# A change to a kernel

A Trainium2 kernel in raw Bass. Each change is traced through the code before it is run; then its result is given, and at the end why.

## The inputs

From the reference program:

~~~python
D_MODEL = 1024
BATCH = 1
SEQ = 256
DEPTH = 1
CHUNK = 64
SSM_INNER = 1024
SSM_HEAD_DIM = 64
SSM_HEADS = SSM_INNER // SSM_HEAD_DIM
SSM_GROUPS = 2
SSM_STATE = 128
SSM_CONV = 4
SSM_CONV_DIM = SSM_INNER + 2 * SSM_GROUPS * SSM_STATE
LRU_WIDTH = 1024
LRU_BLOCKS = 16
LRU_BLOCK = LRU_WIDTH // LRU_BLOCKS
LRU_CONV = 4
LRU_C = 8.0
FFN_DIM = 3072
FFN_CONV = 3
N_BRANCHES = 2
RMS_EPS = 1e-6
IN_SPLITS = (
    SSM_INNER,
    SSM_INNER + SSM_CONV_DIM,
    SSM_INNER + SSM_CONV_DIM + SSM_HEADS,
    SSM_INNER + SSM_CONV_DIM + SSM_HEADS + LRU_WIDTH,
    SSM_INNER + SSM_CONV_DIM + SSM_HEADS + 2 * LRU_WIDTH,
)
N_IN = SSM_INNER + SSM_CONV_DIM + SSM_HEADS + 2 * LRU_WIDTH + N_BRANCHES * D_MODEL
DEPTH_2 = 2
QBLOCK = 128
HEAD_DIM = 64
EPS = 1e-6
H_FOX = 8
H_CHK = 8
N_LEFT_CHUNKS = 8
BAND = (N_LEFT_CHUNKS + 1) * CHUNK
REL_CLIP = 256
N_REL = CHUNK - 1 + REL_CLIP + 1
FORGET_BIAS = 3.0
H_SB = 8
H_MLA = 8
Q_LORA = 384
KV_LORA = 256
NOPE_DIM = 64
ROPE_DIM = 32
def setup_inputs(seed=0):
    out = dict(first_inputs(seed))
    for name, value in second_inputs(seed + 1).items():
        if name != "x":
            out[name + "_2"] = value
    return out
def setup_inputs(seed=0):
    import zlib
    import numpy as np
    out = dict(_drawn_inputs(seed))
    spreads = {}
    factors = {'lru_br': 8.0,
     'lru_bi': 8.0,
     'gate_b': 7.972,
     'ffn_conv_b': 2.901,
     'norm_mix_2': 2.996,
     'rel_bias_2': 4.567,
     'q_norm_2': 8.0,
     'kv_norm_2': 8.0}
    for name, (base, spread) in spreads.items():
        noise = np.random.default_rng([zlib.crc32(name.encode()), seed]).standard_normal(out[name].shape)
        drawn = base * np.exp(spread * noise) if base else spread * noise
        out[name] = __import__('jax').numpy.asarray(drawn.astype(out[name].dtype))
    for name, factor in factors.items():
        out[name] = (out[name] * factor).astype(out[name].dtype)
    return out
~~~

## The kernel

This version passes the check below. Parts that the changes do not touch are left out, as marked.

~~~python
import concourse.bass as bass
import numpy as np
from concourse import mybir
P = 128
T = 256
TB = T // P
D = 1024
KD = D // P
EPS = 1e-6
NEG = -1.0e30
CHUNK = 64
SSM_TILES = 8
# ... lines 13 to 19 left out
Q_KT, KV_KT = 3, 2
R = 4
BLOCKS = 8
BANKS = 4
# ... lines 24 to 53 left out
FIRST, TILES, SLABS, LAST_UNIT = plan()
COUNT = {name: count for name, count, _ in LAYERS}
def columns():
    at, n = {}, 0
    for name, width in [
        ("mix_pre", 8), ("mix_post", 8), ("xbc_w", 48), ("xbc_b", 12), ("skip", 8), ("ssm_norm", 8), ("lx_w", 32),
        ("lx_b", 8), ("br", 8), ("bi", 8), ("lam", 8), ("gate_b", 16), ("ffn_pre", 8), ("ffn_post", 8),
        ("ffn_w", 3 * 48), ("ffn_b", 48), ("mix2", 16), ("mlp2", 16), ("final", 8), ("q_norm", 3), ("kv_norm", 2),
# ... lines 62 to 66 left out
COL, NCOL = columns()
# ... lines 68 to 71 left out
NORMS = [
    ("mix_pre", 8, 1 / D), ("ssm0", 4, 2 / D), ("ssm1", 4, 2 / D), ("mix_post", 8, 1 / D), ("ffn_pre", 8, 1 / D),
    ("ffn_post", 8, 1 / D), ("mix2_0", 8, 1 / D), ("mlp2_0", 8, 1 / D), ("mix2_1", 8, 1 / D),
    ("q_norm", Q_KT, 1 / (Q_KT * P)), ("kv_norm", KV_KT, 1 / (KV_KT * P)), ("mlp2_1", 8, 1 / D), ("final", 8, 1 / D),
]
NORM = {name: i for i, (name, _, _) in enumerate(NORMS)}
DIRECT = ("mix_pre", "ffn_pre", "mix2_0", "mlp2_0", "mlp2_1")
ADDS = [sum(n - 1 for name, n, _ in NORMS[:i] if name not in DIRECT) for i in range(len(NORMS) + 1)]
PARTS = [sum(n - 1 for name, n, _ in NORMS[:i] if name in DIRECT) for i in range(len(NORMS) + 1)]
SQ_SLOTS = 4
SQUARES = [sum(n for _, n, _ in NORMS[:i]) for i in range(len(NORMS) + 1)]
def build(nc, x_t, consts, positions, stream, lru_r, lru_i, rel, out_t):
    fp32, fp32r, bf16, i32 = mybir.dt.float32, mybir.dt.float32r, mybir.dt.bfloat16, mybir.dt.int32
    ALU, ACT = mybir.AluOpType, mybir.ActivationFunctionType
    sb = lambda name, *shape, dt=fp32: nc.alloc_sbuf_tensor(name, list(shape), dt)
    RAW = sb("weights_raw", P, R, BLOCKS * P)
    WH = sb("weights_hi", P, R, BLOCKS * P, dt=fp32r)
    WL = sb("weights_lo", P, R, BLOCKS * P, dt=fp32r)
    C = sb("consts", P, NCOL)
    X = sb("residual", P, KD, T)
    HH, HL = (sb(f"hidden_{part}", P, KD, T, dt=fp32r) for part in ("hi", "lo"))
# ... lines 93 to 99 stand in the diff
    keep_incl = sb("keep_incl", P, S3, dt=bf16)
    keep_strict = sb("keep_strict", P, S3, dt=bf16)
    neg_strict = sb("neg_strict", P, S3, dt=bf16)
    neg_causal = sb("neg_causal", P, S3, dt=bf16)
    neg_chunk = sb("neg_chunk", P, S3, dt=bf16)
    neg_tri = sb("neg_tri", P, P)
    neg_one = sb("neg_one", P, P)
    S = sb("scores", P, 2, S3)
    M = sb("weights", P, 2, S3)
    PT = sb("weights_turned", P, 2, S3)
    ST = sb("stats", P, 2, 8)
    POS = sb("positions_sb", P, T, dt=i32)
    EPSC = sb("eps_column", P, 1)
    a = lambda lo, n: A[:, lo:lo + n, :]
    flat = lambda lo, n: A[:, lo:lo + n, :].rearrange("p a t -> p (a t)")
    XS, BC, XC, GATE, ZS, G = a(0, 8), a(8, 4), a(12, 8), a(20, 8), a(28, 8), a(36, 8)
    CBM = flat(8, 3).rearrange("p (g n) -> p g n", g=2)
    XDT = flat(44, 8).rearrange("p (b h d) -> p b h d", b=TB, d=64)
# ... lines 118 to 126 left out
    V = flat(16, 4).rearrange("p (b n) -> p b n", b=TB)
    Q2, K2 = a(20, 4), a(24, 4)
    V2 = flat(28, 4).rearrange("p (b n) -> p b n", b=TB)
    AQ, BK = a(32, 4), a(36, 4)
# ... lines 131 to 134 left out
    RT = a(0, 4)
    DT, ACS = sb("dt_steps", 16, T), sb("a_cumsum", 16, T)
    NEGA = sb("neg_a", 16, 1)
    COLS = sb("dt_columns", P, TB, 2, SSM_HEADS)
    LSP = sb("lru_softplus", P, 6, KD)
    HB = sb("half_biases", P, 32)
# ... lines 141 to 146 stand in the diff
    consts_in, blk_in, bias_in, pos_in = sems("consts_in blk_in bias_in pos_in")
    x_in = sems("x_in0 x_in1")
    tables, blk_zero, bias_ready = sems("tables blk_zero bias_ready")
    unit, = sems("unit_done")
# ... lines 151 to 157 stand in the diff
    sp_in, sp_exp, dt_ready, nega, acs_ready = sems("softplus_in softplus_exp dt_ready neg_a acs_ready")
    colt, cols_ready, xst, xdt_ready, cbt, cbm_ready = sems("colt cols_ready xs_turned xdt_ready cb_done cbm_ready")
    bcast, seg_ready, decay_ready, m_ready, y_mm = sems("acs_broadcast seg_ready decay_ready m_ready y_mm")
    ys_ready, yg_ready, yn_ready, ya_hi, ya_ready = sems("ys_ready yg_ready yn_ready ya_hi ya_ready")
    lam_ready, half_bias, rg_mm, rg_ready, ag_ready, th_ready = sems("lam_ready half_bias rg_mm rg_ready ag_ready th_ready")
    m2_ready, ix_ready, mult_ready, bx_ready, scanned = sems("m2_ready ix_ready mult_ready bx_ready scanned")
    y_normed, = sems("y_normed")
    yb32, yb_hi, yb_ready, mg32, mg_hi, mg_ready = sems("yb_float32 yb_hi yb_ready merged_float32 merged_hi merged_ready")
    gelu_done, f32_ready, f_hi, f_ready = sems("gelu_done f_float32 f_hi f_ready")
    relu_done, zs_ready = sems("relu_done zs_ready")
    cum_ready, dtile_zero, dtile_in = sems("cum_ready dtile_zero dtile_in")
    s_mm, s_max, s_bias, p_exp, p_norm, pt_mm = sems("scores_done scores_max exp_bias weights_exp weights_normed turned")
    pt_ready, pv_mm, o_hi, o_ready = sems("turned_out pv_done heads_hi heads_out")
    z_abs, z_exp, z_ln, lm_ready, arg_mm, arg_ready, a_exp = sems("z_abs z_exp z_ln lm_ready arg_mm arg_ready a_exp")
    ang_ready, sin_ready, trig_ready, kcopy = sems("ang_ready sin_ready trig_ready kcopy")
    out_ready, stored = sems("out_ready stored")
    FREE, counts = {}, {x_ready: 2 * KD}
    def frees(layer, s):
        for n in range(COUNT[layer]):
            counts[s] = counts.get(s, 0) + 1
            FREE[FIRST[layer] + n] = (s, counts[s])
# ... lines 179 to 185 stand in the diff
                     ("c_q c_kv q_sb k_sb v_sb k_rope", evac), ("q_mla", dve_take), ("k_mla v_mla", evac),
                     ("cd_out_a cd_out_b", x_ready), ("mlp_up1a", evac), ("mlp_down1a", x_ready), ("mlp_up1b", evac),
# ... lines 188 to 195 stand in the diff
        return C[:, COL[name]:COL[name] + n]
    def dyn(i):
        return slice(i, i + 1) if isinstance(i, int) else bass.ds(i, 1)
    def tile_bank(layer, n):
        return bank[(FIRST[layer] + n) % BANKS]
    def unit_of(layer, n):
        return TILES[FIRST[layer] + n][1]
    def slab_of(layer, n):
        return TILES[FIRST[layer] + n][0][-1][0]
    def square_used(q):
        i = max(i for i in range(len(NORMS)) if SQUARES[i] <= q)
        name, n, _ = NORMS[i]
        k = q - SQUARES[i]
        if name not in DIRECT:
            return added, ADDS[i] + max(k, 1)
        return (ms_ready, i + 1) if k == n - 1 else (ms_part, PARTS[i] + k + 1)
    ALL_TABLES = 22
    block = nc.Block()
    with block:
# ... lines 215 to 242 left out
                sp.wait_ge(lo_ready[i % R], i // R)
                sp.dma_start(RAW[:, i % R, :], stream[i]).then_inc(slab_in[i % R], 16)
            for k in range(KD):
                sp.wait_ge(out_ready, k + 1)
                sp.dma_start(out_t[:, k, :], Y[:, k, :]).then_inc(stored, 16)
            sp.wait_ge(stored, 16 * KD)
# ... lines 249 to 256 stand in the diff
            for dst, src in ((BLKR, lru_r), (BLKI, lru_i)):
# ... lines 258 to 270 stand in the diff
                    part = tile[:, d * P:d * P + P]
                    pool.affine_select(out=part, in_=part, compare_op=ALU.is_ge, fill=fill, base=base,
                                       pattern=[[colm, P]], channel_multiplier=row).then_inc(tables, 1)
            for d in (0, 2):
                part = neg_chunk[:, d * P + CHUNK:d * P + P]
                pool.affine_select(out=part, in_=part, compare_op=ALU.is_ge, fill=NEG, base=-CHUNK,
                                   pattern=[[0, CHUNK]], channel_multiplier=1).then_inc(tables, 1)
            pool.affine_select(out=neg_tri[:, :], in_=neg_tri[:, :], compare_op=ALU.is_ge, fill=0.0, base=0,
                               pattern=[[-1, P]], channel_multiplier=1).then_inc(tables, 1)
# ... lines 280 to 292 left out
            through("proj_ssm")
# ... lines 294 to 296 left out
            for n in range(KD):
                ahead("g1", n)
# ... lines 299 to 304 left out
            for n in range(KD):
                ahead("proj_lru", n)
                pool.wait_ge(dve_take, taken("proj_lru", n))
                pool.tensor_tensor(MG[:, n, :], MG[:, n, :], HT[:, n % 4, :], ALU.add).then_inc(mg32, 1)
            through("mix_out")
# ... lines 310 to 328 left out
            for base in (0, 64):
                pool.memset(AQ[base:base + 2], 1.0).then_inc(dtile_zero, 1)
                pool.memset(BK[base:base + 2], 1.0).then_inc(dtile_zero, 1)
# ... lines 332 to 336 left out
        def _(pe):
            def block_products(out, slot, blk, hi, lo, first, last, half=None):
                cols = slice(blk * P, blk * P + P)
                for n, (w, x) in enumerate(((WH, hi), (WH, lo), (WL, hi))):
                    w = w[:, slot, cols]
                    lhs, rhs = (w, x) if half is None else (x[:, half * P:half * P + P], w)
                    mm = pe.matmul(out, lhs, rhs, start=(first and n == 0), stop=(last and n == 2))
                return mm
            def dense_tile(t, hi, lo, token_major=False, ready=None):
                pieces, _, depth = TILES[t]
                b = bank[t % BANKS]
                if t >= BANKS:
                    pe.wait_ge(*FREE[t - BANKS])
                halves = range(TB) if token_major else (None,)
                assert not token_major or len(pieces) == 1
                for slab, blocks in pieces:
                    pe.wait_ge(lo_ready[slab % R], slab // R + 1)
                    for half in halves:
                        out = b[:, 0:T] if half is None else b[:, half * P:half * P + P]
                        for blk, k in blocks:
                            if ready:
                                pe.wait_ge(ready[0], ready[1] + k + 1)
                            mm = block_products(out, slab % R, blk, hi[:, k, :], lo[:, k, :], k == 0, k == depth - 1, half)
                    mm.then_inc(unit, 1)
            in_front = set()
            def front(name, hi, lo, ready, count=3):
                tiles = range(FIRST[name], FIRST[name] + count)
                in_front.update(tiles)
                for t in tiles:
                    if t >= BANKS:
                        pe.wait_ge(*FREE[t - BANKS])
                for k in range(KD):
                    pe.wait_ge(ready[0], ready[1] + k + 1)
                    for t in tiles:
# ... lines 371 to 373 left out
                        mm = block_products(bank[t % BANKS][:, 0:T], slab % R, blocks[k][0], hi[:, k, :], lo[:, k, :], k == 0, k == KD - 1)
                        if k == KD - 1:
                            mm.then_inc(unit, 1)
            def layer(name, hi, lo, hooks=None, ready=None, **kw):
                for n in range(COUNT[name]):
                    if FIRST[name] + n not in in_front:
                        dense_tile(FIRST[name] + n, hi, lo, ready=ready if n == 0 else None, **kw)
                    if hooks and n in hooks:
                        hooks[n]()
            def loop_layer(name, hi, lo, per, ready=None):
                t0, depth = FIRST[name], TILES[FIRST[name]][2]
# ... lines 385 to 387 left out
                own, first_taken = FREE[t0]
# ... lines 389 to 393 left out
                with pe.Fori(1, COUNT[name] // per) as it:
                    for j in range(per):
                        pe.wait_ge(own, it * per + (first_taken + j - BANKS))
                        for s in range(slabs):
                            slab = s0 + j * slabs + s
                            pe.wait_ge(lo_ready[slab % R], it * (per * slabs // R) + (slab // R + 1))
                            for blk in range(BLOCKS):
                                k = s * BLOCKS + blk
# ... lines 402 to 421 stand in the diff
            def dt_columns():
                pe.wait_ge(acs_ready, 1)
                pe.wait_ge(tables, ALL_TABLES)
                for b in range(TB):
                    for n, src in enumerate((ACS, DT)):
                        mm = pe.matmul(N5[:, (2 * b + n) * 16:(2 * b + n) * 16 + 16], src[:, b * P:b * P + P],
                                       ident[0:16, 0:16], start=True, stop=True)
                mm.then_inc(colt, 1)
            def cb():
                pe.wait_ge(act_in, XBC_TILES)
                for g in range(2):
                    b, bt, ct = (N6, N7)[g], BC[:, g, :], BC[:, 2 + g, :]
                    pe.matmul(b[:, 0:T], bt[:, 0:P], ct, start=True, stop=True)
                    pe.matmul(b[:, T:S3], bt[:, P:T], ct[:, P:T], start=True, stop=True).then_inc(cbt, 1)
            def turn_xs(b):
# ... lines 437 to 439 left out
                for j in range(SSM_TILES):
                    mm = pe.transpose((N6, N7)[j // 4][:, (j % 4) * P:(j % 4) * P + P], XS[:, j, b * P:b * P + P], ident[:, :])
                    if j % 4 == 3:
                        mm.then_inc(xst, 1)
            def lru_gates(j):
                if j == 0:
                    pe.wait_ge(blk_in, 64)
                    pe.wait_ge(conv, XBC_TILES + KD)
# ... lines 448 to 452 left out
            def head_bcast(h):
                if h >= 1:
                    pe.wait_ge(seg_ready, h)
                pe.matmul(N4[:, 0:T], ident[0:16, h:h + 1].to_broadcast([16, P]), ACS[:, :],
                          start=True, stop=True).then_inc(bcast, 1)
            def head_y(h):
# ... lines 459 to 461 left out
                b, rows = (N6, N7)[h // 2 % 2], slice(64 * (h % 2), 64 * (h % 2) + 64)
# ... lines 463 to 469 left out
            layer("ly", HH, HL, {0: dt_columns, 1: cb, 3: lambda: turn_xs(0), 5: lambda: turn_xs(1)})
            pe.wait_ge(cols_ready, 1)
            pe.wait_ge(xdt_ready, 4)
            layer("lx", HH, HL, {n: (lambda n=n: heads(n)) for n in range(8)})
            layer("z", HH, HL, {n: (lambda n=n: heads(n + 8)) for n in range(8)})
            def after_g0(n):
# ... lines 476 to 484 stand in the diff
            layer("g1", HH, HL)
            layer("proj_lru", FH[:, 8:16, :], FL[:, 8:16, :], ready=(yb_ready, 0))
            layer("mix_out", FH, FL, ready=(mg_ready, 0))
            mean_square("mix_post")
            mean_square("ffn_pre")
            front("ffn_up_a", HH, HL, (h_ready, 8))
            loop_layer("ffn_up_a", HH, HL, 8)
            loop_layer("ffn_down_a", FH, FL, 4, (f_ready, 0))
            loop_layer("ffn_up_b", HH, HL, 8)
            loop_layer("ffn_down_b", FH, FL, 8, (f_ready, F_TILES))
            mean_square("ffn_post")
            mean_square("mix2_0")
            front("fa", HH, HL, (h_ready, 16))
            layer("q_fox", HH, HL)
            layer("k_fox", HH, HL)
            layer("v_fox", HH, HL, token_major=True)
            def score_head(kind, n, h, q, k):
                if n >= 2:
                    pe.wait_ge(s_max, 2 * (n - 1))
                b = (N4, N5)[n % 2]
                rows = slice(64 * (h % 2), 64 * (h % 2) + 64)
                for qb, lo, cols in ((0, 0, P), (1, P, T)):
                    if kind == "mla":
                        mm = pe.matmul(b[:, lo:lo + cols], q[:, h, qb * P:qb * P + P], k[:, h, 0:cols], start=True, stop=True)
                        continue
                    mm = pe.matmul(b[:, lo:lo + cols], q[rows, h // 2, qb * P:qb * P + P], k[rows, h // 2, 0:cols],
                                   start=True, stop=(kind != "fox"))
                    if kind == "fox":
                        mm = pe.matmul(b[:, lo:lo + cols], AQ[rows, h // 2, qb * P:qb * P + P], BK[rows, h // 2, 0:cols],
                                       start=False, stop=True)
                mm.then_inc(s_mm, 1)
            def turn_head(n):
# ... lines 517 to 519 left out
                for c in range(3):
                    mm = pe.transpose(N6[:, c * P:c * P + P], M[:, n % 2, c * P:c * P + P], ident[:, :])
                mm.then_inc(pt_mm, 1)
            def weigh_head(n, h, v, w, w_ready, count):
# ... lines 524 to 528 left out
                pe.matmul(N7[rows, 0:T], v[:, 0, c], w[:, 0:T], start=True, stop=False)
                pe.matmul(N7[rows, P:T], v[:, 1, c], w[:, T:S3], start=False, stop=True).then_inc(pv_mm, 1)
# ... lines 531 to 538 left out
            def softmax_over(name, ready, kind, n0, o0, q, k, v):
                score_head(kind, n0, 0, q, k)
                for i in range(HEADS + 2):
                    if i + 1 < HEADS:
                        score_head(kind, n0 + i + 1, i + 1, q, k)
                    if i < COUNT[name]:
                        dense_tile(FIRST[name] + i, FH, FL, ready=ready if i == 0 else None)
# ... lines 546 to 550 left out
            def fox(i):
                if i == 0:
                    pe.wait_ge(evac, taken("v_fox", 3))
                    pe.wait_ge(dtile_in, 32 * HEADS)
                softmax_step(i, "fox", 0, 0, Q, K, V)
            layer("q_chk", HH, HL, {n: (lambda n=n: fox(n)) for n in range(4)})
            layer("k_chk", HH, HL, {n: (lambda n=n: fox(n + 4)) for n in range(4)})
            layer("v_chk", HH, HL, {n: (lambda n=n: fox(n + 8)) for n in range(2)}, token_major=True)
            pe.wait_ge(evac, taken("v_chk", 3))
            softmax_over("ab_out_a", (o_ready, 0), "chk", 8, 8, Q2, K2, V2)
            layer("ab_out_b", FH[:, 4:8, :], FL[:, 4:8, :], ready=(o_ready, 4))
            mean_square("mlp2_0")
            def mlp(which, h0, f0):
                front(f"mlp_up{which}a", HH, HL, (h_ready, h0))
                loop_layer(f"mlp_up{which}a", HH, HL, 4)
                loop_layer(f"mlp_down{which}a", FH, FL, 4, (f_ready, f0))
                loop_layer(f"mlp_up{which}b", HH, HL, 4)
                loop_layer(f"mlp_down{which}b", FH, FL, 4, (f_ready, f0 + F_TILES))
            mlp(0, 24, FFN_PAIRS)
# ... lines 570 to 576 stand in the diff
                if h >= 2:
                    pe.wait_ge(arg_ready, h - 1)
                b = (N5, N6)[h % 2]
                rows = slice(64 * (h % 2), 64 * (h % 2) + 64)
                pe.matmul(b[:, 0:T], K2[rows, h // 2, 0:P], Q2[rows, h // 2, :], start=True, stop=False, skip_group_check=True)
                pe.matmul(b[:, T:S3], K2[rows, h // 2, P:T], Q2[rows, h // 2, P:T], start=False, stop=False,
                          skip_group_check=True).then_inc(s_mm, 1)
            def sb_suffix(h):
                pe.wait_ge(lm_ready, 2 * (h + 1))
                b, lm = (N5, N6)[h % 2], S[:, h % 2, :]
                pe.matmul(b[:, 0:T], neg_tri[:, :], lm[:, 0:T], start=False, stop=False, skip_group_check=True)
                pe.matmul(b[:, P:T], neg_one[:, :], lm[:, T:S3], start=False, stop=False, skip_group_check=True)
                pe.matmul(b[:, T:S3], neg_tri[:, :], lm[:, T:S3], start=False, stop=True,
                          skip_group_check=True).then_inc(arg_mm, 1)
            def stick(i):
                if i == 0:
                    pe.wait_ge(evac, taken("v_sb", 3))
# ... lines 594 to 600 left out
            layer("k_rope", HH, HL, {n: (lambda n=n: stick(n)) for n in range(2)})
            layer("q_mla", HH, HL, {n: (lambda n=n: stick(n + 2)) for n in range(HEADS)}, ready=(h_ready, 40))
            layer("k_mla", HH[:, Q_KT:, :], HL[:, Q_KT:, :], ready=(h_ready, 40 + Q_KT))
            layer("v_mla", HH[:, Q_KT:, :], HL[:, Q_KT:, :], token_major=True)
            pe.wait_ge(evac, taken("v_mla", 3))
            pe.wait_ge(dve_take, taken("q_mla", HEADS - 1))
            pe.wait_ge(kcopy, 1)
            softmax_over("cd_out_a", (o_ready, 8), "mla", 16, 24, Q, K, V)
            layer("cd_out_b", FH[:, 4:8, :], FL[:, 4:8, :], ready=(o_ready, 12))
            mean_square("mlp2_1")
            mlp(1, 45, FFN_PAIRS + MLP_TILES)
            mean_square("final")
        @block.scalar
        def _(act):
# ... lines 615 to 623 left out
                    rounded[0] += 1
            def square(name, k, src):
                i = NORM[name]
                if SQUARES[i] + k >= SQ_SLOTS:
                    act.wait_ge(*square_used(SQUARES[i] + k - SQ_SLOTS))
                act.activation(SQ[:, (SQUARES[i] + k) % SQ_SLOTS, :], src, ACT.Square).then_inc(squared, 1)
# ... lines 630 to 636 stand in the diff
            def round_next():
                round_slab(rounded[0])
                rounded[0] += 1
            def round_hidden(base, last_reader=None, n=KD, src=HT, between=()):
                if last_reader:
                    act.wait_ge(unit, unit_of(last_reader, COUNT[last_reader] - 1))
                for k in range(n):
                    act.wait_ge(h32, base + k + 1)
                    act.activation(HH[:, k, :], src[:, k % src.shape[1], :], ACT.Copy).then_inc(h_hi, 1)
# ... lines 646 to 654 left out
            for k in range(KD):
                if k % 4 == 0:
                    act.wait_ge(x_in[k // 4], 16)
                square("mix_pre", k, X[:, k, :])
            act.wait_ge(tables, 2)
# ... lines 660 to 667 left out
            def tap(name, n, out):
                act.activation(out, tile(name, n), ACT.Identity, bias=col(name + "_b", n),
                               scale=col(name + "_w", 4 * n + 3)).then_inc(conv0, 1)
            def silu(n):
                act.wait_ge(conv, n + 1)
# ... lines 673 to 681 left out
            for n in range(KD):
                ahead("ly", n)
                act.activation(GATE[:, n, :], tile("ly", n), ACT.Gelu_apprx_tanh).then_inc(evac, 1)
# ... lines 685 to 691 left out
            for n in range(KD):
                ahead("z", n)
                act.activation(ZS[:, n, :], tile("z", n), ACT.Tanh, scale=0.5).then_inc(zs_ready, 1)
                decay(8 + n)
            act.wait_ge(half_bias, 3)
            def round_ya(k):
                act.wait_ge(yn_ready, k + 1)
                act.activation(FH[:, k, :], YS[:, k, :], ACT.Copy).then_inc(ya_hi, 1)
            for n in range(KD):
                ahead("g0", n)
                if n in (4, 5):
                    std(("ssm0", "ssm1")[n - 4])
                act.activation(G[:, n, :], tile("g0", n), ACT.Tanh, bias=HB[:, n:n + 1], scale=0.5).then_inc(evac, 1)
                if n == 0:
                    act.wait_ge(ys_ready, SSM_TILES)
                if n in (1, 2):
                    for k in range(4):
                        act.wait_ge(yg_ready, 4 * (n - 1) + k + 1)
                        square(("ssm0", "ssm1")[n - 1], k, YS[:, 4 * (n - 1) + k, :])
                act.wait_ge(rg_mm, n + 1)
                act.activation(TH[:, n, :], N5[:, 0:T], ACT.Tanh, bias=HB[:, 16 + n:17 + n], scale=0.5).then_inc(rg_ready, 1)
                act.activation(IG[:, n, :], N5[:, T:2 * T], ACT.Tanh, bias=HB[:, 24 + n:25 + n], scale=0.5).then_inc(rg_ready, 1)
# ... lines 714 to 717 left out
            for n in range(KD):
                ahead("proj_ssm", n)
                act.wait_ge(rg_ready, 2 * n + 1)
                act.activation(AG[:, n, :], TH[:, n, :], ACT.Exp, bias=LSP[:, 4, n:n + 1], scale=LSP[:, 4, n:n + 1]).then_inc(ag_ready, 1)
                act.activation(TH[:, n, :], TH[:, n, :], ACT.Tanh, bias=LSP[:, 3, n:n + 1], scale=LSP[:, 3, n:n + 1]).then_inc(th_ready, 1)
# ... lines 723 to 725 left out
            for n in range(KD):
                ahead("g1", n)
                act.wait_ge(dve_take, taken("proj_ssm", n))
                act.activation(G[:, n, :], tile("g1", n), ACT.Tanh, bias=HB[:, 8 + n:9 + n], scale=0.5).then_inc(evac, 1)
                if n == 0:
                    for j in range(KD):
                        act.wait_ge(m2_ready, j + 1)
                        act.activation(TH[:, j, :], TH[:, j, :], ACT.Sqrt, scale=0.25).then_inc(mult_ready, 1)
# ... lines 734 to 737 left out
            def round_merged(k):
                act.wait_ge(mg32, k + 1)
                act.activation(FH[:, k, :], MG[:, k, :], ACT.Copy, scale=0.5).then_inc(mg_hi, 1)
            for n in range(KD):
                ahead("proj_lru", n)
                act.wait_ge(unit, unit_of("proj_lru", n))
                round_merged(n)
            act.preload_act_table_set("sqrt_and_others")
# ... lines 746 to 753 stand in the diff
                residual_square("ffn_pre", k, k + 1)
            std("ffn_pre")
            round_hidden(8, "g1")
            c0 = taken("ffn_up_a")
            def ffn_turn(name, p0, it, first_turn, slab0):
                u0, turn = unit_of(name, 0), (0 if first_turn else it)
                for j in range(2):
                    p = it * 2 + (p0 + j)
                    for half in range(2):
# ... lines 763 to 768 left out
                        act.activation(CV[:, 2 * j + half, :], b[:, 0:T], ACT.Identity,
                                       bias=C[:, dyn(at + COL["ffn_b"])], scale=C[:, dyn(at * 3 + (COL["ffn_w"] + 2))]).then_inc(conv0, 1)
# ... lines 771 to 773 left out
                    act.wait_ge(conv, p * 2 + c0)
# ... lines 775 to 784 left out
            ffn_up("ffn_up_a", 0, ("ffn_down_a", 0))
            for n in range(KD):
                ahead("ffn_down_a", n)
                act.activation(Y[:, n, :], tile("ffn_down_a", n), ACT.Copy).then_inc(evac, 1)
            ffn_up("ffn_up_b", F_TILES, ("ffn_down_b", 0))
            act.preload_act_table_set("sqrt_and_others")
            for n in range(KD):
                ahead("ffn_down_b", n)
                act.wait_ge(y_sum, n + 1)
                square("ffn_post", n, Y[:, n, :])
# ... lines 795 to 800 left out
            def evac_tile(name, n, out, scale=1.0, rows=slice(0, P)):
                ahead(name, n)
                act.activation(out[rows, n, :], tile(name, n)[rows, :], ACT.Copy, scale=scale).then_inc(evac, 1)
            def evac_v(name, n, v):
                ahead(name, n)
                src = tile(name, n).rearrange("p (b n) -> p b n", b=TB)
                act.activation(v[:, :, n * P:n * P + P], src, ACT.Copy).then_inc(evac, 1)
            def out_pair(pair):
                act.wait_ge(pv_mm, 2 * pair + 2)
                act.activation(FH[:, pair % 8, :], N7[:, 0:T], ACT.Copy).then_inc(o_hi, 1)
            def softmax_step(i, n0, o0, scale):
                if i >= 4 and i % 2 == 0:
                    out_pair((o0 + i - 4) // 2)
                if i < HEADS:
                    n = n0 + i
                    act.wait_ge(s_bias, n + 1)
                    for qb, (lo, cols) in enumerate(((0, P), (P, T))):
                        act.activation(S[:, n % 2, lo:lo + cols], S[:, n % 2, lo:lo + cols], ACT.Exp,
                                       bias=ST[:, n % 2, 2 + qb:3 + qb], scale=scale,
# ... lines 820 to 863 left out
            def mlp_up(name, f0):
                slab0, u0, e0 = rounded[0], unit_of(name, 0), taken(name)
                def relu(it, j, turn):
# ... lines 867 to 869 left out
                    act.activation(RT[:, j, :], tile_bank(name, j)[:, 0:T], ACT.Relu).then_inc(evac, 1)
                def round_square(it, j):
                    act.wait_ge(evac, it * 4 + (e0 + j))
# ... lines 873 to 888 left out
            for n in range(Q_KT):
                evac_tile("c_q", n, LAT)
                act.wait_ge(evac, taken("c_q", n))
                square("q_norm", n, LAT[:, n, :])
            for n in range(KV_KT):
                evac_tile("c_kv", n, LAT[:, Q_KT:, :])
                act.wait_ge(evac, taken("c_kv", n))
# ... lines 896 to 899 left out
                evac_tile("q_sb", n, Q2, 0.125)
            for n in range(4):
                evac_tile("k_sb", n, K2)
# ... lines 903 to 905 left out
            def stick_step(i):
                if i < HEADS:
# ... lines 908 to 913 left out
                    act.activation(s, s, ACT.Exp, scale=-1.0).then_inc(z_exp, 1)
                    act.wait_ge(z_exp, i + 1)
                    act.activation(s, s, ACT.Ln, bias=1.0).then_inc(z_ln, 1)
# ... lines 917 to 921 left out
            for n in range(2):
                evac_tile("k_rope", n, KR)
                stick_step(n)
                if n == 1:
                    round_hidden(40, "k_rope", n=Q_KT + KV_KT, src=LAT)
# ... lines 927 to 942 left out
        def _(dve):
# ... lines 944 to 959 left out
            def add_square(name, k):
                i = NORM[name]
                if k == 0 or name in DIRECT:
                    return
                sq = lambda n: SQ[:, (SQUARES[i] + n) % SQ_SLOTS, :]
                dve.wait_ge(squared, SQUARES[i] + k + 1)
                if k == 1:
                    if i:
                        dve.wait_ge(ms_ready, i)
                    tt(ACC[:, :], sq(0), sq(1), ALU.add).then_inc(added, 1)
# ... lines 970 to 981 stand in the diff
            def split_next():
                split_slab(split[0])
                split[0] += 1
            def pre_norm(name, base, c=None, at=0, between=()):
                r = rstd(name)
                for k in range(KD):
                    stt(out=HT[:, k % 4, :], in0=X[:, k, :], scalar=col(c or name, at + k), in1=r, op0=ALU.mult, op1=ALU.mult).then_inc(h32, 1)
                    if k >= 1:
                        low_hidden(k - 1, base, HT)
                    if k in between:
                        split_next()
                low_hidden(KD - 1, base, HT)
            def softplus(part, i, v, src, bias, scale, t, out, s, bank_taken=None):
                e, p, q = t[1], t[0], t[2]
                if part == 0:
                    first = ts(v, src, scale, bias, ALU.mult, ALU.add)
# ... lines 998 to 1023 left out
            def dt_part(part):
# ... lines 1025 to 1028 left out
                if part == 2:
# ... lines 1030 to 1032 left out
                    dve.wait_ge(tables, ALL_TABLES)
                    dve.tensor_tensor_scan(ACS[:, :], ones[rows, :], SP[rows, 4, :], 0.0, ALU.mult, ALU.add).then_inc(acs_ready, 1)
            dt_part(0)
            started = [0]
            def taps(name, n, out, k=4):
# ... lines 1038 to 1045 left out
                last.then_inc(conv, 1)
# ... lines 1047 to 1060 left out
            def turned_xs(b):
                for half in range(2):
                    dve.wait_ge(xst, 2 * b + half + 1)
                    hs = slice(8 * half, 8 * half + 8)
                    tt(XDT[:, b, hs, :], (N6, N7)[half][:, :].rearrange("p (h d) -> p h d", d=64),
                       COLS[:, b, 1, hs].unsqueeze(2).to_broadcast([P, 8, 64]), ALU.mult).then_inc(xdt_ready, 1)
            for n in range(KD):
# ... lines 1068 to 1072 left out
                if n == 1:
                    dve.wait_ge(cbt, 2)
                    for g in range(2):
                        tt(CBM[:, g, :], (N6, N7)[g][:, 0:S3], keep_incl[:, :], ALU.mult).then_inc(cbm_ready, 1)
                if n in (3, 5):
                    turned_xs((n - 3) // 2)
            def decay_args(h):
                dve.wait_ge(bcast, h + 1)
                ts(S[:, h % 2, 0:T], N4[:, 0:T], COLS[:, 0, 0, h:h + 1], 0.0, ALU.subtract, ALU.min)
                ts(S[:, h % 2, T:S3], N4[:, P:T], COLS[:, 1, 0, h:h + 1], 0.0, ALU.subtract, ALU.min).then_inc(seg_ready, 1)
# ... lines 1083 to 1087 left out
            def skip(j):
                dve.wait_ge(y_mm, 2 * j + 2)
                stt(out=YS[:, j, :], in0=XS[:, j, :], scalar=col("skip", j), in1=(N6, N7)[j % 2][:, 0:T],
                    op0=ALU.mult, op1=ALU.add).then_inc(ys_ready, 1)
            def gate_y(j):
                dve.wait_ge(ys_ready, j + 1)
                dve.wait_ge(dve_take, taken("z", j))
# ... lines 1095 to 1102 left out
            for n in range(KD):
                ahead("z", n)
                dve.wait_ge(zs_ready, n + 1)
                stt(out=ZS[:, n, :], in0=ZS[:, n, :], scalar=1.0, in1=tile_bank("z", n)[:, 0:T], op0=ALU.add, op1=ALU.mult).then_inc(dve_take, 1)
# ... lines 1107 to 1117 left out
                less(FL[:, k, :], YS[:, k, :], FH[:, k, :]).then_inc(ya_ready, 1)
            for n in range(KD):
                ahead("g0", n)
                if n == 0:
                    skip(7)
                    gate_y(7)
                if n in (1, 3):
# ... lines 1125 to 1132 stand in the diff
                if n in (6, 7):
                    for k in range(4):
                        low_ya(4 * (n - 6) + k)
            recurrence_in(KD - 1)
            for n in range(KD):
                ahead("proj_ssm", n)
# ... lines 1139 to 1142 left out
                dve.wait_ge(unit, unit_of("proj_ssm", n))
                dve.wait_ge(evac, taken("g0", n))
                stt(out=MG[:, n, :], in0=G[:, n, :], scalar=1.0, in1=tile_bank("proj_ssm", n)[:, 0:T], op0=ALU.add, op1=ALU.mult).then_inc(dve_take, 1)
# ... lines 1146 to 1151 left out
            for n in range(KD):
                ahead("g1", n)
# ... lines 1154 to 1163 left out
            for n in range(KD):
                ahead("proj_lru", n)
                dve.wait_ge(unit, unit_of("proj_lru", n))
                dve.wait_ge(evac, taken("g1", n))
                stt(out=HT[:, n % 4, :], in0=G[:, n, :], scalar=1.0, in1=tile_bank("proj_lru", n)[:, 0:T], op0=ALU.add, op1=ALU.mult).then_inc(dve_take, 1)
                if n >= 1:
                    low_merged(n - 1)
            low_merged(KD - 1)
            def post_norm(name):
                r = rstd(name)
                for k in range(KD):
                    stt(out=Y[:, k, :], in0=Y[:, k, :], scalar=col(name, k), in1=r, op0=ALU.mult, op1=ALU.mult).then_inc(y_normed, 1)
# ... lines 1176 to 1181 stand in the diff
            first_start, first_conv = started[0], taken("ffn_up_a") - 1
            def low_inner(k, j, count):
                dve.wait_ge(f_hi, count)
                less(FL[:, dyn(k), :], CV[:, 2 * j, :], FH[:, dyn(k), :]).then_inc(f_ready, 1)
            def ffn_turn(name, p0, it, first_turn, slab0):
                turn = 0 if first_turn else it
                for j in range(2):
                    p = it * 2 + (p0 + j)
                    for half in range(2):
# ... lines 1191 to 1199 left out
                        last.then_inc(conv, 1)
# ... lines 1201 to 1203 left out
                    dve.wait_ge(conv, p * 2 + (first_conv + 2))
# ... lines 1205 to 1213 left out
            ffn_up("ffn_up_a", 0, ("ffn_down_a", 0))
# ... lines 1215 to 1217 left out
            for n in range(KD):
                ahead("ffn_down_b", n)
                dve.wait_ge(evac, taken("ffn_down_a", n))
# ... lines 1221 to 1227 left out
            def forget_part(part):
# ... lines 1229 to 1233 left out
                if part == 2:
                    dve.wait_ge(cum_ready, 2)
                    dve.tensor_tensor_scan(NCUM, ones[rows, :], SP[rows, 4, :], 0.0, ALU.mult, ALU.add).then_inc(cum_ready, 1)
# ... lines 1237 to 1240 left out
            def out_pair(pair):
                dve.wait_ge(o_hi, pair + 1)
                less(FL[:, pair % 8, :], N7[:, 0:T], FH[:, pair % 8, :]).then_inc(o_ready, 1)
            def scores_max(kind, i, n0, scale):
# ... lines 1245 to 1252 left out
                for qb, (lo, cols) in enumerate(((0, P), (P, T))):
                    dve.tensor_tensor_reduce(out=S[:, n % 2, lo:lo + cols], in0=b[:, lo:lo + cols], in1=add[:, lo:lo + cols],
                                             scale=1.0, scalar=-3.0e38, op0=ALU.add, op1=ALU.max,
                                             accum_out=ST[:, n % 2, qb:qb + 1]).then_inc(s_max, 1)
                dve.wait_ge(s_max, 2 * (n + 1))
                ts(ST[:, n % 2, 2:4], ST[:, n % 2, 0:2], -scale, None, ALU.mult).then_inc(s_bias, 1)
# ... lines 1259 to 1303 left out
            def mlp_up(name, f0):
                slab0 = split[0]
                with dve.Fori(0, F_TILES // 4) as it:
                    for j in range(4):
                        split_slab(slab0 + j, it, R)
                        dve.wait_ge(evac, it * 4 + (taken(name) + j))
# ... lines 1310 to 1339 left out
            dve.wait_ge(trig_ready, 2)
            dve.tensor_copy(TQ[64:96, :], COS[64:96, :]).then_inc(trig_ready, 1)
            dve.tensor_copy(TQ[96:P, :], SIN[96:P, :]).then_inc(trig_ready, 1)
            add_residual("mlp_down0b", "mix2_1")
            pre_norm("mix2_1", 32, "mix2", KD)
            for n in range(Q_KT):
# ... lines 1346 to 1352 stand in the diff
                ahead("c_kv", n)
            for n in range(4):
# ... lines 1355 to 1366 stand in the diff
                    dve.wait_ge(arg_mm, h + 1)
                    if h >= 2:
                        dve.wait_ge(pv_mm, 16 + h - 1)
                    tt(M[:, h % 2, :], b[:, 0:S3], neg_strict[:, :], ALU.add).then_inc(arg_ready, 1)
                if i < HEADS:
                    h, b, s = i, (N5, N6)[i % 2], S[:, i % 2, :]
# ... lines 1373 to 1375 left out
                    tt(s, s, keep_strict[:, :], ALU.mult).then_inc(lm_ready, 1)
# ... lines 1377 to 1381 left out
            for k in range(Q_KT + KV_KT):
                low_hidden(k, 40, LAT)
            for n in range(HEADS):
                ahead("q_mla", n)
                dve.wait_ge(unit, unit_of("q_mla", n))
                tt(Q[:, n, :], tile_bank("q_mla", n)[:, 0:T], TQ, ALU.mult).then_inc(dve_take, 1)
                stick_step(n + 2)
            stick_step(HEADS + 2)
            dve.wait_ge(evac, taken("k_rope", 1))
# ... lines 1391 to 1394 left out
            dve.tensor_copy(K[hi, :, :], KF[hi, :].unsqueeze(1).to_broadcast([64, HEADS, T])).then_inc(kcopy, 1)
# ... lines 1396 to 1406 left out
            r = rstd("final")
# ... lines 1408 to 1500 left out
~~~

## The check

Each version is built for the chip and then run in the instruction-level simulator with its race detector on. The run must end, and the outputs must be finite and agree with the reference within bounds. A version can fail by a data race, a semaphore race, a deadlock, NaN or inf, wrong values, a read of memory that it has not written, or a refusal by the build. The simulator fills memory that was never written with NaN and refuses most reads of bytes that still belong to an earlier tile.

## Change 1, to the kernel above

~~~diff
--- before.py
+++ after.py
@@ -93,7 +93,7 @@
     FH, FL = (sb(f"inner_{part}", P, F_TILES, T, dt=fp32r) for part in ("hi", "lo"))
     SQ = sb("squares", P, SQ_SLOTS, T)
     ACC = sb("square_sum", P, T)
-    RS = sb("rstd", P, 3, T)
+    RS = sb("rstd_columns", P, 3, TB)
     A = sb("arena", P, 72, T)
     ident = sb("ident", P, P)
     ones = sb("ones", P, T)
@@ -141,6 +141,7 @@
     NB = sb("neg_b_forget", HEADS, 1)
     bank = [nc.alloc_psum_tensor(f"bank{i}", [P, 512], fp32) for i in range(8)]
     N4, N5, N6, N7 = bank[4:]
+    SPREAD = N4[:, T:2 * T]
     def sems(names):
         return [nc.alloc_semaphore(name) for name in names.split()]
     slab_in = [nc.alloc_semaphore(f"slab_in{s}") for s in range(R)]
@@ -151,7 +152,7 @@
     hi_ready, = sems("weights_hi_ready")
     lo_ready = [nc.alloc_semaphore(f"weights_lo_ready{s}") for s in range(R)]
     squared, added, ms_part, ms_ready = sems("squared squares_added ms_part ms_ready")
-    std_ready, rstd_ready = sems("std_ready rstd_ready")
+    std_ready, rstd_ready, spread = sems("std_ready rstd_ready rstd_spread")
     h32, h_hi, h_ready, x_ready, step = sems("h_float32 h_hi h_ready x_ready dve_step")
     evac, conv, conv0, act_in, dve_take, y_evac = sems("evac conv_done conv_started act_in_place dve_take y_evac")
     tap_done, u_taken, y_sum = sems("tap_done u_taken y_sum")
@@ -179,7 +180,7 @@
     def taken(layer, n=0):
         return FREE[FIRST[layer] + n][1]
     for names, s in [("dt", u_taken), ("xbc", conv), ("ly", evac), ("lx", conv), ("z", dve_take), ("g0", evac),
-                     ("proj_ssm", dve_take), ("g1", evac), ("proj_lru", dve_take), ("ffn_up_a", conv),
+                     ("proj_ssm", dve_take), ("g1", evac), ("proj_lru", dve_take), ("mix_out", y_evac), ("ffn_up_a", conv),
                      ("ffn_down_a", evac), ("ffn_up_b", conv), ("ffn_down_b", y_sum), ("fa", u_taken),
                      ("q_fox k_fox v_fox q_chk k_chk v_chk", evac), ("ab_out_a ab_out_b", x_ready), ("mlp_up0a", evac),
                      ("mlp_down0a", x_ready), ("mlp_up0b", evac), ("mlp_down0b", x_ready),
@@ -188,8 +189,6 @@
                      ("mlp_down1b", x_ready)]:
         for name in names.split():
             frees(name, s)
-    for n in range(KD):
-        FREE[FIRST["mix_out"] + n] = (squared, SQUARES[NORM["mix_post"]] + n + 1)
     def col(name, n=0, rows=slice(0, P)):
         return C[rows, COL[name] + n:COL[name] + n + 1]
     def col_n(name, n):
@@ -249,8 +248,11 @@
         @block.gpsimd
         def _(pool):
             pool.dma_start(POS[:, :], positions.to_broadcast([P, T])).then_inc(pos_in, 16)
-            for tile, value in ((ones, 1.0), (EPSC, EPS)):
+            for tile, value in ((ones, 1.0), (EPSC, EPS), (ident, 0.0)):
                 pool.memset(tile[:, :], value).then_inc(tables, 1)
+            pool.wait_ge(tables, 3)
+            pool.affine_select(out=ident[:, :], in_=ident[:, :], compare_op=ALU.not_equal, fill=1.0, base=0,
+                               pattern=[[-1, P]], channel_multiplier=1).then_inc(tables, 1)
             pool.memset(BLKR, 0.0).then_inc(blk_zero, 1)
             pool.memset(BLKI, 0.0).then_inc(blk_zero, 1)
             pool.wait_ge(blk_zero, 2)
@@ -258,13 +260,11 @@
                 for half in range(2):
                     rows = slice(64 * half, 64 * half + 64)
                     pool.dma_start(dst[rows, :, rows], src[half]).then_inc(blk_in, 16)
-            fills = [(ident, 0.0), (keep_incl, 1.0), (keep_strict, 1.0), (neg_strict, 0.0),
+            fills = [(keep_incl, 1.0), (keep_strict, 1.0), (neg_strict, 0.0),
                      (neg_causal, 0.0), (neg_chunk, 0.0), (neg_tri, -1.0), (neg_one, -1.0)]
             for tile, value in fills:
                 pool.memset(tile[:, :], value).then_inc(tables, 1)
-            pool.wait_ge(tables, 2 + len(fills))
-            pool.affine_select(out=ident[:, :], in_=ident[:, :], compare_op=ALU.not_equal, fill=1.0, base=0,
-                               pattern=[[-1, P]], channel_multiplier=1).then_inc(tables, 1)
+            pool.wait_ge(tables, 4 + len(fills))
             for tile, fill, base, row, colm in [(keep_incl, 0.0, 0, -1, 1), (keep_strict, 0.0, -1, -1, 1),
                                                 (neg_strict, NEG, -1, -1, 1), (neg_causal, NEG, 0, 1, -1)]:
                 for d in (0, 2):
@@ -402,20 +402,35 @@
                                 mm = block_products(bank[(t0 + j) % BANKS][:, 0:T], slab % R, blk, hi[:, k, :], lo[:, k, :],
                                                     k == 0, k == depth - 1)
                             mm.then_inc(unit, 1)
-            def mean_square(name):
+            def sum_square(name):
                 i = NORM[name]
                 if i:
                     pe.wait_ge(std_ready, i)
-                if name not in DIRECT:
-                    pe.wait_ge(added, ADDS[i + 1])
-                    pe.matmul(N4[:, 0:T], ones[:, 0:P], ACC[:, :], start=True, stop=True).then_inc(ms_ready, 1)
-                    return
                 n = NORMS[i][1]
-                for k in range(n):
-                    pe.wait_ge(squared, SQUARES[i] + k + 1)
-                    mm = pe.matmul(N4[:, 0:T], ones[:, 0:P], SQ[:, (SQUARES[i] + k) % SQ_SLOTS, :], start=(k == 0), stop=(k == n - 1))
+                parts = range(n) if name in DIRECT else (n - 1,)
+                for k in parts:
+                    if name in DIRECT:
+                        pe.wait_ge(squared, SQUARES[i] + k + 1)
+                        sq = SQ[:, (SQUARES[i] + k) % SQ_SLOTS, :]
+                    else:
+                        pe.wait_ge(added, ADDS[i + 1])
+                        sq = ACC
+                    for b in range(TB):
+                        mm = pe.matmul(N4[:, b:b + 1], sq[:, b * P:b * P + P], ones[:, 0:1], start=(k == parts[0] and b == 0),
+                                       stop=(k == n - 1 and b == TB - 1), skip_group_check=True)
                     mm.then_inc(ms_ready if k == n - 1 else ms_part, 1)
-            pe.wait_ge(tables, 2)
+            def spread_rstd(name, wait=None):
+                i = NORM[name]
+                if wait:
+                    pe.wait_ge(*wait)
+                pe.wait_ge(rstd_ready, i + 1)
+                for b in range(TB):
+                    mm = pe.matmul(SPREAD[:, b * P:b * P + P], RS[:, i % 3, b:b + 1].to_broadcast([P, P]), ident[:, :], start=True, stop=True)
+                mm.then_inc(spread, 1)
+            def mean_square(name):
+                sum_square(name)
+                spread_rstd(name)
+            pe.wait_ge(tables, 4)
             mean_square("mix_pre")
             front("dt", HH, HL, (h_ready, 0))
             layer("xbc", HH, HL)
@@ -476,9 +491,12 @@
                 if n == 0:
                     heads(SSM_HEADS)
                 if n == 3:
-                    mean_square("ssm0")
+                    sum_square("ssm0")
                 if n == 4:
-                    mean_square("ssm1")
+                    sum_square("ssm1")
+                    spread_rstd("ssm0")
+                if n == 5:
+                    spread_rstd("ssm1", (yn_ready, 4))
                 lru_gates(n)
             layer("g0", HH, HL, {n: (lambda n=n: after_g0(n)) for n in range(8)})
             layer("proj_ssm", FH, FL, ready=(ya_ready, 0))
@@ -570,7 +588,8 @@
             mean_square("mix2_1")
             front("c_q", HH, HL, (h_ready, 32))
             layer("c_kv", HH, HL)
-            layer("q_sb", HH, HL, {0: lambda: mean_square("q_norm"), 2: lambda: mean_square("kv_norm")})
+            layer("q_sb", HH, HL, {0: lambda: sum_square("q_norm"), 1: lambda: spread_rstd("q_norm"), 2: lambda: sum_square("kv_norm"),
+                                   3: lambda: spread_rstd("kv_norm", (h32, 40 + Q_KT))})
             layer("k_sb", HH, HL)
             layer("v_sb", HH, HL, token_major=True)
             def sb_scores(h):
@@ -630,7 +649,7 @@
             def std(name):
                 i = NORM[name]
                 act.wait_ge(ms_ready, i + 1)
-                act.activation(RS[:, i % 3, :], N4[:, 0:T], ACT.Sqrt, bias=EPSC[:, :], scale=NORMS[i][2]).then_inc(std_ready, 1)
+                act.activation(RS[:, i % 3, :], N4[:, 0:TB], ACT.Sqrt, bias=EPSC[:, :], scale=NORMS[i][2]).then_inc(std_ready, 1)
             def residual_square(name, k, count):
                 act.wait_ge(x_ready, count)
                 square(name, k, X[:, k, :])
@@ -746,8 +765,8 @@
             for n in range(KD):
                 ahead("mix_out", n)
                 p = tile("mix_out", n)
+                square("mix_post", n, p)
                 act.activation(Y[:, n, :], p, ACT.Copy).then_inc(y_evac, 1)
-                square("mix_post", n, p)
             ahead("ffn_up_a", 0)
             std("mix_post")
             for k in range(KD):
@@ -970,12 +989,16 @@
                 else:
                     dve.wait_ge(added, ADDS[i] + k - 1)
                     tt(ACC[:, :], ACC[:, :], sq(k), ALU.add).then_inc(added, 1)
-            def rstd(name):
+            def invert(name):
                 i = NORM[name]
                 dve.wait_ge(std_ready, i + 1)
                 dve.reciprocal(RS[:, i % 3, :], RS[:, i % 3, :]).then_inc(rstd_ready, 1)
-                dve.wait_ge(rstd_ready, i + 1)
-                return RS[:, i % 3, :]
+            def spread_out(name):
+                dve.wait_ge(spread, NORM[name] + 1)
+                return SPREAD
+            def rstd(name):
+                invert(name)
+                return spread_out(name)
             def low_hidden(k, base, src):
                 dve.wait_ge(h_hi, base + k + 1)
                 less(HL[:, k, :], src[:, k % src.shape[1], :], HH[:, k, :]).then_inc(h_ready, 1)
@@ -1125,8 +1148,10 @@
                     for k in range(4):
                         add_square(("ssm0", "ssm1")[n // 2], k)
                 if n in (4, 5):
-                    r = rstd(("ssm0", "ssm1")[n - 4])
-                    for k in range(4 * (n - 4), 4 * (n - 4) + 4):
+                    invert(("ssm0", "ssm1")[n - 4])
+                if n in (5, 6):
+                    r = spread_out(("ssm0", "ssm1")[n - 5])
+                    for k in range(4 * (n - 5), 4 * (n - 5) + 4):
                         stt(out=YS[:, k, :], in0=YS[:, k, :], scalar=col("ssm_norm", k), in1=r, op0=ALU.mult, op1=ALU.mult).then_inc(yn_ready, 1)
                 if n >= 1:
                     recurrence_in(n - 1)
@@ -1176,6 +1201,7 @@
             for n in range(KD):
                 ahead("mix_out", n)
                 add_square("mix_post", n)
+            dve.wait_ge(y_evac, KD)
             post_norm("mix_post")
             pre_norm("ffn_pre", 8)
             ahead("ffn_up_a", 0)
@@ -1346,7 +1372,7 @@
                 ahead("c_q", n)
                 add_square("q_norm", n)
             def latent(name, k0, n):
-                r = rstd(name)
+                r = spread_out(name)
                 for k in range(k0, k0 + n):
                     stt(out=LAT[:, k, :], in0=LAT[:, k, :], scalar=col(name, k - k0), in1=r, op0=ALU.mult, op1=ALU.mult).then_inc(h32, 1)
             for n in range(KV_KT):
@@ -1355,12 +1381,16 @@
                 ahead("q_sb", n)
                 if n == 1:
                     add_square("kv_norm", 1)
+                    invert("q_norm")
+                if n == 2:
                     latent("q_norm", 0, Q_KT)
                 if n == 3:
-                    latent("kv_norm", Q_KT, KV_KT)
+                    invert("kv_norm")
             for name in ("k_sb", "v_sb"):
                 for n in range(4):
                     ahead(name, n)
+                    if name == "k_sb" and n == 0:
+                        latent("kv_norm", Q_KT, KV_KT)
             def stick_step(i):
                 if 1 <= i <= HEADS:
                     h, b = i - 1, (N5, N6)[(i - 1) % 2]
~~~

### Trace

1. Hunks in order.
- RS shrinks to [P,3,2]. SPREAD = N4[:,256:512] is new, and so is semaphore `spread`.
- mix_out's FREE moves from `squared` to `y_evac`.
- Pool builds `ident` earlier, and the `tables` count is rearranged.
- PE: `mean_square` splits into `sum_square` (N4[:,0:2]) and `spread_rstd` (SPREAD). The start wait becomes tables 4.
- PE hooks for ssm0/ssm1 (g0 n=3,4,5) and q_norm/kv_norm (q_sb n=0..3) change.
- ACT: `std` reads N4[:,0:TB]; in mix_out, square goes before copy.
- DVE: `rstd` splits into `invert` and `spread_out`. The ssm scaling moves to n=5,6, a wait on y_evac 8 is added, and `latent` moves.

2. Do the table counts still hold? Pool makes 3 memsets, waits for 3, then one select gives 4. Seven fills give 11, which is `4 + len(fills)`. Then 4·2 + 2 + 1 = 11 selects make 22 = ALL_TABLES. PE's wait for 4 covers `ones` and `ident`. ACT's wait for 2 covers EPSC, the second memset. Consistent.

3. Arithmetic. The sum has lhsT = sq[:,128 tokens] and rhs = ones[:,0:1], so out is [128,1] in column b. For the first k, b=0 has start=True and b=1 has start=False. The Trainium skill's PSUM page says the start clears the bits of the whole bank and a clear bit means overwrite, so column 1 is overwritten, then both columns accumulate. For a non-direct norm, parts=(n-1,), so start and stop fall on that single k. The spread gives out[m,t] = sum_k RS[k]·ident[k,t] = RS[t], the wanted row on all partitions. Its second start=True clears only bits, so the first half's data stays. Values are right.

4. Operands. ACT writes RS [P,2] from N4[:,0:2], matching shapes. DVE `stt` takes in0 from SBUF and in1 = SPREAD from PSUM, one PSUM tensor, which is legal. `ACC` is sliced as a 2-D handle. fp32 matmul operands from SBUF are legal.

5. mix_out. `frees` gives y_evac 1..8. ACT issues square(n) and then copy(n) with y_evac; ACT is strict FIFO, and both are on the reader's engine. ffn_up_a's front waits for the copies. Y is rewritten by `post_norm` after `dve.wait_ge(y_evac, KD)`. That closes Y.

6. ssm0/ssm1 (i=1,2).
- PE n=3: sum ssm0. ACT n=4: std ssm0, std_ready 2. DVE n=4: invert, rstd_ready 2.
- PE n=4: sum ssm1 waits std_ready 2, then spread ssm0 waits rstd_ready 2, then lru_gates(4).
- Can ACT's std(ssm1) at n=5 read N4 while PE spreads ssm0? ACT n=4 already waited `rg_mm, n + 1` = 5, posted by gates issued after the spread, and matmuls complete in program order. Ordered.
- Can DVE read SPREAD during that std? At n=5 DVE runs `invert("ssm1")` first, which waits std_ready 3. Ordered.
- PE n=5 spreads ssm1 after `(yn_ready, 4)`, so ssm0's four reads are over.
- No cycle: std(ssm1) comes before ACT's tile 5, and DVE's n=5 work needs only the n=4 spread. The round_ya calls in lines 714-717 are left out.

7. Is every later sum ordered against DVE's reads of SPREAD, which lie in the same bank N4? Take mix_post (i=3), then ffn_pre (i=4).
- DVE `post_norm`: `r = rstd(name)` is SPREAD. Eight `stt` read it, k=0..7, each posting y_normed.
- The residual add is outside this loop; its lines are left out. ACT squares ffn_pre's part k after x_ready k+1, a per-k chain: `residual_square("ffn_pre", k, k + 1)`.
- PE `sum_square("ffn_pre")` waits std_ready 4, met before mix_post's spread, then `squared` ≥ SQUARES[4]+1 for k=0, then writes N4[:,0:1] and N4[:,1:2].
- That square needs only X part 0, hence y_normed 1 if the add follows per k as the counts suggest. DVE may then be at k=2 or 3, reading N4[:,256:512]. The printed waits contain nothing that holds PE until y_normed 8.
Before, `post_norm` read r from SBUF, so N4 was not touched by DVE here.

8. The same question where the lines are printed: q_norm (i=9), kv_norm (i=10).
- PE hook 1: spread q_norm. Hook 2: `sum_square("kv_norm")` waits std_ready 10, met by std of q_norm, and `added, ADDS[11]`, posted by DVE at n=1 before `invert("q_norm")`. It then writes N4[:,0:2].
- DVE n=2: `latent("q_norm", 0, Q_KT)` waits `spread` 10 and reads SPREAD three times.
- Between spread 10 and the kv sum, PE has only q_sb tile 2, whose waits are slab and bank-release semaphores. The guard `(h32, 40 + Q_KT)` stands on the spread at hook 3, not on this sum.
So a PE write and DVE reads meet in bank N4, in all four quadrants, with no edge. ACT's std of kv_norm may read N4 alongside too; its position is left out.

9. Do disjoint columns excuse this? The PSUM page states that TensorE write with VectorE read in one bank × quadrant collides even at disjoint columns, and asks for a guard by bank × quadrant. They do not.

10. The other places. ffn_post followed by mix2_0 repeats step 7's structure. Pre-norm readers (mix_pre, ffn_pre, mix2_0, mlp2_0, mix2_1, mlp2_1) finish before h_ready's last count, which the front waits on, so later score, broadcast or sum writes into N4 come afterward. For q_norm, hook 1 waits rstd_ready from DVE n=1; hook 3 waits h32 43 from DVE n=2; kv's latent at k_sb 0 follows. No cycle appears.

11. Weighing. Values, counts and progress trace clean. What remains is the shared bank: sums into N4[:,0:2] unordered with DVE reads of N4[:,256:512]. The first is ffn_pre's sum beside mix_post's scaling, likely to overlap in time, then mix2_0, then kv_norm. The forecast is a PSUM bank conflict reported as a data race. The doubt is whether the detector counts disjoint bytes of one bank.

Verdict before the run: it fails with a data race (chance of passing: 37 in 100).

### Result

The version failed with a data race.

~~~text
PsumBankConflict: PSUM bank conflict (core 0): PE WRITE(bank4) and the earlier DVE READ(bank4) both use PSUM bank 4, partitions 0-31, and nothing orders them: the earlier instruction is DVE instruction #359 and engine PE is only synchronized with DVE instructions through #352.
Prior Instruction I-12749 : DVE TensorScalarPtr out=[dt.float32@arena_set+4864:[[18432, 128], [1, 256]]] in=[dt.float32@arena_set+4864:[[18432, 128], [1, 256]], dt.float32@consts_set+15:[[430, 128], [1, 1]], dt.float32@bank4_set+256:[[512, 128], [1, 256]]] op0=AluOpType.mult reverse0=False op1=AluOpType.mult reverse1=False apply_transpose=False is_tensor_scalar_addr=False is_scalar_tensor_tensor=True is_tensor_tensor_scan=False negate_second_output=False  update:S[y_normed]++1
Current Instruction I-2661 :  PE Matmult wait:S[squared]>=25 out=[dt.float32@bank4_set:[[512, 128], [1, 1]]] in=[dt.float32@ones_set:[[256, 128], [1, 1]], dt.float32@squares_set:[[1024, 128], [1, 128]]] start_tensor_calc=True stop_tensor_calc=False tile_size=(128, 128) tile_position=(0, 0) 
~~~

## Trying a fix

Step 7 found this: in bank 4, PE's `ffn_pre` sum waits only for `squared` 25 while DVE #359, a `mix_post` scaling, reads columns 256 onward. Step 8 adds `kv_norm`; step 10 adds `mix2_0`. Each sum must wait for the preceding norm's last `SPREAD` read.

~~~diff
--- before.py
+++ after.py
@@ -403,6 +403,8 @@
                                                     k == 0, k == depth - 1)
                             mm.then_inc(unit, 1)
-            def sum_square(name):
+            def sum_square(name, wait=None):
                 i = NORM[name]
+                if wait:
+                    pe.wait_ge(*wait)
                 if i:
                     pe.wait_ge(std_ready, i)
@@ -428,6 +430,6 @@
                     mm = pe.matmul(SPREAD[:, b * P:b * P + P], RS[:, i % 3, b:b + 1].to_broadcast([P, P]), ident[:, :], start=True, stop=True)
                 mm.then_inc(spread, 1)
-            def mean_square(name):
-                sum_square(name)
+            def mean_square(name, wait=None):
+                sum_square(name, wait)
                 spread_rstd(name)
             pe.wait_ge(tables, 4)
@@ -505,5 +507,5 @@
             layer("mix_out", FH, FL, ready=(mg_ready, 0))
             mean_square("mix_post")
-            mean_square("ffn_pre")
+            mean_square("ffn_pre", (y_normed, KD))
             front("ffn_up_a", HH, HL, (h_ready, 8))
             loop_layer("ffn_up_a", HH, HL, 8)
@@ -512,5 +514,5 @@
             loop_layer("ffn_down_b", FH, FL, 8, (f_ready, F_TILES))
             mean_square("ffn_post")
-            mean_square("mix2_0")
+            mean_square("mix2_0", (y_normed, 2 * KD))
             front("fa", HH, HL, (h_ready, 16))
             layer("q_fox", HH, HL)
@@ -589,5 +591,5 @@
             front("c_q", HH, HL, (h_ready, 32))
             layer("c_kv", HH, HL)
-            layer("q_sb", HH, HL, {0: lambda: sum_square("q_norm"), 1: lambda: spread_rstd("q_norm"), 2: lambda: sum_square("kv_norm"),
+            layer("q_sb", HH, HL, {0: lambda: sum_square("q_norm"), 1: lambda: spread_rstd("q_norm"), 2: lambda: sum_square("kv_norm", (h32, 40 + Q_KT)),
                                    3: lambda: spread_rstd("kv_norm", (h32, 40 + Q_KT))})
             layer("k_sb", HH, HL)
~~~

`y_normed` 8 and 16 end the two post-norm scalings, and `h32` 43 ends `q_norm`'s; DVE needs only spreads that PE issued before each wait, so no printed cycle appears. ACT's `std` follows the guarded sum. Other sums follow `h_ready` or DVE's later `added`. The doubt is a left-out DVE or ACT wait on later PE work, or a second fault behind the first; most paths trace clean. Chance of passing: 86 in 100.

The patched version passed the check.

The pass confirms that the three guards restore order by bank and that no left-out wait closes a cycle; the patched version was not run on a chip. No run tested the `mix2_0` or `kv_norm` guard alone. It cures the fault but gives up the overlap of these sums with the preceding scaling. The cause's "waits only for `squared` 25" is false: `pe.wait_ge(std_ready, i)` comes first. Hook 3's `h32` guard is now redundant.

## Why change 1 failed

The deciding rule, on the Trainium skill's PSUM page, is that two engines must be ordered per bank and quadrant, even at disjoint columns. Before the change `rstd` returned a slice of RS in SBUF, so the scalings read no PSUM bank and PE's next sum needed no order behind them. A chip would be harmed if the accesses overlap: that page reports error 1004 and wrong read data.

The trace in hindsight. Step 7 decided it: it named `sum_square("ffn_pre")` against mix_post's SPREAD reads. Step 9 supplied the bank rule.

Step 7's link from X part 0 to the first `y_normed` rested on left-out add lines; the gap between #352 and #359 fits it. Its "k=2 or 3" was a guess about timing. Step 8 left the place of kv_norm's std open, also unprinted; in the patched version that std follows the guarded sum through `ms_ready`, wherever it stands.

The result settles step 11's doubt: disjoint columns of one bank do count. The failing run ended before it reached the mix2_0 and kv_norm sums, so their faults rest on the trace; the patched version orders both.

To carry over. When a value that one engine reads repeatedly moves from SBUF into unused columns of a PSUM bank, check every access by another engine to that bank in the same quadrants, reads included, for an order before or after those reads, and not only accesses to the same columns.
